# A change to a kernel

A Trainium2 kernel in raw Bass. Each change is traced through the code before it is run; then its result is given, and at the end why.

## The inputs

From the reference program:

~~~python
D_MODEL = 2048
BATCH = 1
SEQ = 256
DEPTH = 1
DEC_BATCH = 8
DEC_SEQ = 8
PAST_LEN = 256
PAGE_SIZE = 128
MIX_WIDTH = D_MODEL
ATTN_WIDTH = MIX_WIDTH // 2
POOL_WIDTH = MIX_WIDTH - ATTN_WIDTH
N_HEADS = 8
HEAD_DIM = ATTN_WIDTH // (2 * N_HEADS)
V_DIM = 2 * HEAD_DIM
ROT_DIM = HEAD_DIM // 4
ROPE_THETA = 500000.0
POOL_WINDOWS = (2, 4, 8, 16)
N_POOL_GROUPS = len(POOL_WINDOWS)
POOL_GROUP_WIDTH = POOL_WIDTH // N_POOL_GROUPS
POOL_HIST = max(POOL_WINDOWS) - 1
IN_WIDTH = 3 * ATTN_WIDTH + POOL_WIDTH
D_FF = 4 * D_MODEL
N_MOD = 6
Q_BLOCK = 128
EPS = 1e-6
kernel_name = "hymba_diffattn_pool_decoder_step"
_drawn_inputs = setup_inputs
def setup_inputs(seed: int = 0) -> dict:
    key = jax.random.key(seed)
    ks = jax.random.split(key, 28)
    n_pages = PAST_LEN // PAGE_SIZE
    n_used = DEC_BATCH * n_pages
    n_phys = (n_used * 5) // 4
    def nrm(k, shape, s):
        return jax.random.normal(k, shape, jnp.float32) * s
    def gain(k, shape):
        return 1.0 + 0.05 * jax.random.normal(k, shape, jnp.float32)
    page_table = jax.random.permutation(ks[7], n_phys)[:n_used].reshape(DEC_BATCH, n_pages).astype(jnp.int32)
    return {
        "x_prompt": nrm(ks[0], (BATCH, SEQ, D_MODEL), 1.0),
        "x_sample": nrm(ks[1], (DEC_BATCH, DEC_SEQ, D_MODEL), 1.0),
        "cache_k": nrm(ks[2], (DEPTH, n_phys, PAGE_SIZE, N_HEADS, 2 * HEAD_DIM), 1.0),
        "cache_v": nrm(ks[3], (DEPTH, n_phys, PAGE_SIZE, N_HEADS, V_DIM), 1.0),
        "state_pool": nrm(ks[4], (DEPTH, DEC_BATCH, POOL_HIST, POOL_WIDTH), 1.0),
        "page_table": page_table,
        "c_prompt": nrm(ks[5], (BATCH, D_MODEL), 1.0),
        "c_sample": nrm(ks[6], (DEC_BATCH, D_MODEL), 1.0),
        "w_ada": nrm(ks[8], (DEPTH, D_MODEL, N_MOD * D_MODEL), 0.5 * D_MODEL ** -0.5),
        "b_ada": nrm(ks[9], (DEPTH, N_MOD * D_MODEL), 0.01),
        "g_pre_mix": gain(ks[10], (DEPTH, D_MODEL)),
        "w_in": nrm(ks[11], (DEPTH, D_MODEL, IN_WIDTH), D_MODEL ** -0.5),
        "lambda_q1": nrm(ks[12], (DEPTH, HEAD_DIM), 0.1),
        "lambda_k1": nrm(ks[13], (DEPTH, HEAD_DIM), 0.1),
        "lambda_q2": nrm(ks[14], (DEPTH, HEAD_DIM), 0.1),
        "lambda_k2": nrm(ks[15], (DEPTH, HEAD_DIM), 0.1),
        "g_subln": gain(ks[16], (DEPTH, V_DIM)),
        "w_pool": nrm(ks[17], (DEPTH, N_POOL_GROUPS, POOL_GROUP_WIDTH, POOL_GROUP_WIDTH), POOL_GROUP_WIDTH ** -0.5),
        "pool_scale": gain(ks[18], (DEPTH, POOL_WIDTH)),
        "w_out": nrm(ks[19], (DEPTH, MIX_WIDTH, D_MODEL), MIX_WIDTH ** -0.5),
        "g_post_mix": gain(ks[20], (DEPTH, D_MODEL)),
        "g_pre_ffn": gain(ks[21], (DEPTH, D_MODEL)),
        "w_ff1": nrm(ks[22], (DEPTH, D_MODEL, D_FF), D_MODEL ** -0.5),
        "w_ff2": nrm(ks[23], (DEPTH, D_FF, D_MODEL), D_FF ** -0.5),
        "g_post_ffn": gain(ks[24], (DEPTH, D_MODEL)),
    }
def setup_inputs(seed=0):
    import zlib
    import numpy as np
    out = dict(_drawn_inputs(seed))
    spreads = {}
    factors = {'b_ada': 3.722,
     'lambda_q1': 4.184,
     'lambda_q2': 189.112,
     'lambda_k2': 3.123,
     'g_subln': 5.7,
     'pool_scale': 5.326,
     'g_post_mix': 3.906,
     'g_pre_ffn': 3.647,
     'g_post_ffn': 4.078}
    for name, (base, spread) in spreads.items():
        noise = np.random.default_rng([zlib.crc32(name.encode()), seed]).standard_normal(out[name].shape)
        drawn = base * np.exp(spread * noise) if base else spread * noise
        out[name] = __import__('jax').numpy.asarray(drawn.astype(out[name].dtype))
    for name, factor in factors.items():
        out[name] = (out[name] * factor).astype(out[name].dtype)
    return out
~~~

## The kernel

This version passes the check below. Parts that the changes do not touch are left out, as marked.

~~~python
import concourse.bass as bass
from concourse import mybir
import numpy as np
P = 128
D = 2048
KT = D // P
NP_, NS = 256, 64
T = NP_ + NS
SEQS, STEPS = 8, 8
NSEQ = 1 + SEQS
HEADS, HD = 8, 64
PAST, PAGE, PAGES = 256, 128, 2
# ... lines 13 to 17 left out
SCALE = HD ** -0.5
EPS = 1e-6
# ... lines 20 to 28 stand in the diff
TOKENS = [0, 128, 192]
PARTED = 12
PAIRS = KT // 2
UNITS = [(0, 1), (1, 2)] + [(2 * g, 2 * g + 2) for g in range(1, PAIRS)]
Q_C4 = QUARTERS
# ... lines 34 to 40 stand in the diff
C_ID, C_DIAG = 0, 128
C_NEWMASK, C_M0, C_M1 = 256, 512, 513
C_FIX, C_END = 514, 578
G_PRE_MIX, G_POST_MIX, G_PRE_FFN, G_POST_FFN, G_POOL, G_SUB, G_END = 0, 16, 32, 48, 64, 72, 73
class Steps:
    def __init__(self, eng, sem):
        self.eng, self.sem, self.base, self.n = eng, sem, 0, 0
    def mark(self, instruction):
        instruction.then_inc(self.sem, 1)
        self.n += 1
    def wait(self):
        self.eng.wait_ge(self.sem, self.base + self.n)
    def then(self, instruction):
        self.mark(instruction)
        self.wait()
    def enter(self, i, per):
        self.start, self.per = self.base + self.n, per
        self.base, self.n = self.start + i * per, 0
    def leave(self, turns):
        assert self.n == self.per, self.n
        self.base, self.n = self.start + turns * self.per, 0
def decoder_step(nc, stream, x_cm, c_cm, kc, vc, table_pg, state_cm, w_pool, bias, gains, lam4, trig, consts,
# ... lines 63 to 65 left out
    ds = bass.ds
# ... lines 67 to 78 left out
    w_hi = [own(f"w_hi{q}", [P, 1024], f32r) for q in range(4)]
    w_lo = [own(f"w_lo{q}", [P, 1024], f32r) for q in range(4)]
    R_H = region(2 * KT * T * 4)
    h_hi, h_lo = at("h_hi", [P, KT, T], f32r, R_H), at("h_lo", [P, KT, T], f32r, R_H + KT * T * 4)
    pool_w = at("pool_w", [P, POOL_GROUPS, 2, 256], f32, R_H)
    x_scaled, m_scaled = at("x_scaled", [P, KT, T], f32, R_H), at("m_scaled", [P, KT, T], f32, R_H + KT * T * 4)
    R_C = region(2 * KT * T * 4)
    m_hi, m_lo = at("m_hi", [P, KT, T], f32r, R_C), at("m_lo", [P, KT, T], f32r, R_C + KT * T * 4)
    v_cm = at("v_cm", [P, HEADS, T], f32, R_C)
# ... lines 88 to 90 left out
    squares = at("squares", [P, KT, T], f32, R_C)
    normed = at("normed", [P, KT, T], f32, R_C + KT * T * 4)
# ... lines 93 to 103 left out
    q_cm, k_cm = back[:, 0:HEADS, :], back[:, HEADS:KT, :]
# ... lines 105 to 109 left out
    R_S = region(5120)
# ... lines 111 to 117 left out
    pair = [at(f"pair{n}", [P, 2, T], f32, R_S + n * 2 * T * 4) for n in range(2)]
    relu = [at(f"relu{n}", [P, T], f32, R_S + n * T * 4) for n in range(2)]
    relu2 = [at(f"relu2{n}", [P, T], f32, R_S + (2 + n) * T * 4) for n in range(2)]
    R_T = region(3 * T * 4)
    cos_sin = at("cos_sin", [P, 2, T], f32, R_T)
    rstd = at("rstd", [P, T], f32, R_T + 2 * T * 4)
# ... lines 124 to 126 left out
    mod = own("mod", [P, 24, 4, NSEQ])
    gate = own("gate", [P, KT, NSEQ])
    scale2 = own("scale2", [P, KT, NSEQ])
    tab = own("tab", [P, C_END])
    gain = own("gain", [P, G_END])
# ... lines 132 to 150 left out
    QUARTER_BANKS = [bank[0], bank[1], bank[3], bank[7]]
# ... lines 152 to 155 left out
    def S(name):
        return nc.alloc_semaphore(name)
    raw_loaded = [[S(f"raw_loaded{s}_{h}") for h in range(2)] for s in range(4)]
    slot_used = [S(f"slot_used{s}") for s in range(4)]
    half_free = S("half_free")
# ... lines 161 to 167 stand in the diff
    parts_summed, parts_copied = S("parts_summed"), S("parts_copied")
    squared, meaned, rooted, normed_s, rstd_s = S("squared"), S("meaned"), S("rooted"), S("normed_s"), S("rstd_s")
    ada_copied, sel_done, mod_done = S("ada_copied"), S("sel_done"), S("mod_done")
    part_turned, part_done = S("part_turned"), S("part_done")
    gate_done, mod_sum = S("gate_done"), S("mod_sum")
    prompt_mod, sample_mod, h_hi_s, h_ready = S("prompt_mod"), S("sample_mod"), S("h_hi_s"), S("h_ready")
# ... lines 174 to 201 left out
    def use_of(use, off):
        return off % 4, use + off // 4
# ... lines 204 to 228 stand in the diff
        k = ap9.shape[1]
        return ap9[:, :, 1:NSEQ].unsqueeze(2).to_broadcast([P, k, STEPS, SEQS])
    def mod_of(first_block):
        return mod[:, first_block:first_block + 4, :, :].rearrange("p b t s -> p (b t) s")
    GATE1, SCALE2, SHIFT2, GATE2 = 8, 12, 16, 20
    def wait_piece(eng, n):
        who = PIECES[n][0]
        eng.wait_ge(x_dve if who == "dve" else x_pool, sum(1 for p in PIECES[:n + 1] if p[0] == who))
# ... lines 237 to 240 left out
    def out_next(t, j):
        if j < 3:
            return OUT_C4 + t, out_use(t), SUPER[j + 1], j + 1
        return (OUT_C4 + t + 1, out_use(t + 1), SUPER[0], 0) if t + 1 < OUT_GROUPS else first_chunk(0)
    block = nc.Block()
# ... lines 246 to 251 stand in the diff
                for h in range(2):
                    half = slice(h * 1024, (h + 1) * 1024)
                    sp.dma_start(raw[s][:, half], stream[ds(4 * i + s, 1), :, half].rearrange("a p n -> p (a n)")).then_inc(
                        raw_loaded[s][h], 16)
        for n, (_, first, end) in enumerate(PIECES):
            wait_piece(sp, n)
            sp.dma_start(y_out[:, first:end, :], x[:, first:end, :]).then_inc(y_stored, 16)
        sp.wait_ge(y_stored, 16 * len(PIECES))
    @block.scalar
    def _(act):
# ... lines 262 to 278 stand in the diff
        def root(src, need_mean, width):
            act.wait_ge(meaned, need_mean)
            act.activation(rstd[:, :], src, ACT.Sqrt, bias=eps, scale=1.0 / width).then_inc(rooted, 1)
        def ada_copy(nb, use, off):
            slot, u = use_of(use, off)
            act.wait_ge(slot_used[slot], 2 * u + 4)
            act.wait_ge(sel_done, nb + 1)
            act.activation(ada_rows[:, :], ADA[:, :], ACT.Copy).then_inc(ada_copied, 1)
        def hi_half(c4, use, off, j, h):
            slot, u = use_of(use, off)
            act.wait_ge(raw_loaded[slot][h], 16 * (u + 1))
            act.wait_ge(half_free, 8 * c4 + (2 * j + h + 1))
            act.activation(w_hi[2 * (j % 2) + h][:, :], raw[slot][:, h * 1024:(h + 1) * 1024], ACT.Copy).then_inc(
                hi_ready, 1)
        def block4(c4, use, offs, following, evac, t):
            for j in range(4):
                if j < 3:
                    nxt = (c4, use, offs[j + 1], j + 1)
                else:
                    nxt = following
                if nxt is not None:
                    for h in range(2):
                        hi_half(*nxt, h)
                wait_chunk(act, c4, j)
# ... lines 303 to 334 stand in the diff
            done = fill_ada(f)[1]
            if done is not None and done < PARTED:
                ada_copy(done, fill(f)[1], fill(f)[2] - 1)
        def evac_fill(f):
            c4, _, _, j = fill(f)
# ... lines 340 to 452 left out
        def evac_out(c4, j, t):
            n = 4 * t + j
            act.wait_ge(sq_summed, n + 1)
            act.activation(out_sq[j % 2][:, :], bank[j % 2][:, 0:T], ACT.Square).then_inc(out_squared, 1)
            act.wait_ge(sample_gated, n + 1)
            freed(act.activation(back[:, n, 0:NP_], bank[j % 2][:, 0:NP_], ACT.Copy, scale=gate[:, n, 0:1]), j)
            act.wait_ge(bank_free[j % 2], 2 * c4 + (BANK_LEAD + j // 2 + 2))
            act.wait_ge(gated_summed, n)
            act.activation(gated_sq[:, :], back[:, n, :], ACT.Square).then_inc(gated_squared, 1)
        def ffn_first(g):
# ... lines 463 to 469 stand in the diff
                for h in range(2):
                    hi_half(*out_next(t, j), h)
# ... lines 472 to 480 left out
        act.activation(root_t, SQ_SUMS, ACT.Sqrt, bias=eps, scale=1.0 / KT).then_inc(rooted, 1)
        scale_m(KT - 1)
        act.wait_ge(total_done, 1)
        act.activation(root_t, total_t, ACT.Sqrt, bias=eps, scale=1.0 / KT).then_inc(rooted, 1)
        shift = mod_of(SHIFT2)
# ... lines 486 to 531 left out
        def mlp_group(g, following, first=False, last=False):
# ... lines 533 to 550 left out
        mlp_group(0, ffn_first(1), first=True)
# ... lines 552 to 555 left out
        act.activation(root_t, LAST_SUMS, ACT.Sqrt, bias=eps, scale=1.0 / KT).then_inc(rooted, 1)
# ... lines 557 to 559 left out
    def _(dve):
        mine = Steps(dve, dstep)
# ... lines 562 to 582 left out
        mine.mark(dve.tensor_scalar(gain[:, G_SUB:G_SUB + 1], gain[:, G_SUB:G_SUB + 1], 1.0 - LAM_INIT, None, ALU.mult))
        def invert_root(turn):
# ... lines 585 to 593 stand in the diff
            dve.tensor_reduce(out, MODT[:, :].rearrange("p (t k s) -> p t s k", t=4, k=4)[:, :, 0:NSEQ, :], AX.X,
                              ALU.add).then_inc(mod_sum, 1)
            dve.wait_ge(mod_sum, nb + 1)
            dve.tensor_tensor(out, out,
                              ada_bias[:, ds(nb, 1), :].rearrange("p a t -> p (a t)").unsqueeze(2).to_broadcast(
                                  [P, 4, NSEQ]), ALU.add).then_inc(mod_done, 1)
        def mod_part(p, use, off):
            slot, u = use_of(use, off)
# ... lines 602 to 607 left out
        def lo_half(c4, use, off, j, h):
            slot, u = use_of(use, off)
            dve.wait_ge(hi_ready, 8 * c4 + (2 * j + h + 1))
            q = 2 * (j % 2) + h
            dve.tensor_tensor(w_lo[q][:, :], raw[slot][:, h * 1024:(h + 1) * 1024], w_hi[q][:, :],
                              ALU.subtract).then_inc(slot_used[slot], 1)
        def block4(c4, use, offs, following, evac, t):
            for j in range(4):
                nxt = (c4, use, offs[j + 1], j + 1) if j < 3 else following
                if nxt is not None:
                    for h in range(2):
                        lo_half(*nxt, h)
# ... lines 620 to 702 stand in the diff
                dve.wait_ge(roped, turn)
            mine.mark(dve.tensor_tensor(rope[2][:, :], src, cos_sin[:, 0, :], ALU.mult))
            mine.mark(dve.stream_shuffle(rope[1][:, :], src, swap))
            mine.wait()
            mine.then(dve.tensor_tensor(rope[3][:, :], rope[1][:, :], cos_sin[:, 1, :], ALU.mult))
            dve.tensor_tensor(dst, rope[2][:, :], rope[3][:, :], ALU.add).then_inc(roped, 1)
# ... lines 709 to 715 stand in the diff
        def rotate_q(f):
            if f < 8:
                wait_evac(fill(f)[0], fill(f)[3])
# ... lines 719 to 849 left out
        attn_lo(slice(4, 8), slice(0, NP_), 2)
# ... lines 851 to 863 stand in the diff
                dve.tensor_tensor(total[:, :], total[:, :], part, ALU.add).then_inc(done, 1)
# ... lines 865 to 922 left out
        shift = mod_of(SHIFT2)
# ... lines 924 to 935 left out
        def pair_gated(g):
            tiles = slice(2 * g, 2 * g + 2)
# ... lines 938 to 943 left out
        def pair_added(g):
            tiles = slice(2 * g, 2 * g + 2)
            dve.wait_ge(pair_mixed, 2 * g + 1)
            dve.tensor_tensor(mixed[:, :, :], x_scaled[:, tiles, :], mixed[:, :, :], ALU.add).then_inc(pair_mixed, 1)
        def unit_scaled(n):
            first, end = UNITS[n]
            count, at_ = end - first, first % 2
            dve.wait_ge(pair_mixed, first + 1 if n < 2 else first + 2)
# ... lines 952 to 958 stand in the diff
            part = seq_view(pair[n % 2][:, 0:count, NP_:T])
            dve.tensor_tensor(part, part, bcast_seq(shift[:, first:end, :]), ALU.add).then_inc(unit_shifted, 1)
        def unit_lo(n):
            first, end = UNITS[n]
# ... lines 963 to 965 left out
            dve.tensor_tensor(h_lo[:, first:end, :], u[:, 0:end - first, :], h_hi[:, first:end, :], ALU.subtract).then_inc(
# ... lines 967 to 1021 left out
        def mlp_group(g, following, first=False, last=False):
# ... lines 1023 to 1050 left out
                evac = evac_ff2_first
            if last:
# ... lines 1053 to 1059 stand in the diff
            block4(c4 + 7, use + 8, PLAIN, following, evac, 3)
        mlp_group(0, ffn_first(1), first=True)
# ... lines 1062 to 1068 left out
        for name, first, end in PIECES:
            if name == "dve":
                parts = PARTS[:, 0:end - first, :]
                mine.then(dve.tensor_tensor(parts, back[:, first:end, :], wide(RSTD3, end - first), ALU.mult))
                dve.tensor_tensor(x[:, first:end, :], x[:, first:end, :], parts, ALU.add).then_inc(x_dve, 1)
# ... lines 1074 to 1076 left out
    def _(pool):
        mine = Steps(pool, pstep)
        pool.dma_start(pages_sb[:, :], table_pg).then_inc(pg_loaded, 16)
        mine.then(pool.memset(k_cm, 0.0))
# ... lines 1081 to 1105 stand in the diff
        pool.wait_ge(v_stored, 16)
        pool.wait_ge(vt_evac, 6)
        def load_pages(cache, dst, b, sems):
            for pg in range(PAGES):
                n = b * PAGES + pg
                page = pool.value_load(pages_sb[0:1, n:n + 1], min_val=0, max_val=cache.shape[0] - 1)
                pool.dma_start(dst[:, b % 2, pg, :], cache[ds(page, 1), :, :].rearrange("a p n -> p (a n)")).then_inc(
# ... lines 1113 to 1166 left out
                    load_pages(vc, v_pages, b, v_loaded)
        pool_tile(7)
# ... lines 1169 to 1175 stand in the diff
            pool.tensor_tensor(seq_view(x_scaled[:, tiles, NP_:T]), seq_view(x[:, tiles, NP_:T]), bcast_seq(scale2[:, tiles, :]),
                               ALU.mult).then_inc(x_scaled_s, 1)
        for n in range(KT):
            tiles = slice(n, n + 1)
# ... lines 1180 to 1184 left out
        for name, first, end in PIECES:
# ... lines 1186 to 1190 left out
    def _(pe):
        def sum_parts(turn):
            pieces = [(4 * g, 4 * g + 4) for g in range(4)]
            n = 0
            for piece, (first, end) in enumerate(pieces):
                pe.wait_ge(squared, 4 * turn + piece + 1)
                for k in range(first, end):
                    rows = slice(n % 4 * 32, n % 4 * 32 + 32)
                    last = pe.matmul(bank[5][rows, 0:T], ones[:, 0:32], squares[:, k, :], start=(n < 4), stop=(n >= KT - 4))
                    n += 1
            last.then_inc(parts_summed, 1)
        def mean_of_parts(turn):
            pe.wait_ge(parts_copied, turn + 1)
            pe.matmul(bank[5][:, 0:T], ones[:, :], rstd[:, :], start=True, stop=True).then_inc(meaned, 1)
        def ada_chunk(nb, use, off, a):
            slot, u = use_of(use, off)
            if a == 0:
                pe.wait_ge(ada_copied, nb + 1)
            for kk in range(4):
                if kk % 2 == 0:
                    pe.wait_ge(raw_loaded[slot][kk // 2], 16 * (u + 1))
                last = pe.matmul(ADA[32 * kk:32 * kk + NSEQ, :], silu_c[:, 4 * a + kk, :],
                                 raw[slot][:, kk * 512:(kk + 1) * 512], start=(a == 0), stop=(a == 3))
            last.then_inc(slot_used[slot], 2)
# ... lines 1215 to 1228 left out
        def ada_turn(nb):
            pe.wait_ge(ada_copied, nb + 2)
            pe.wait_ge(mod_done, nb + 1)
            for t in range(4):
                last = pe.transpose(MODT[:, t * P:(t + 1) * P], ada_rows[:, t * P:(t + 1) * P], ident)
            last.then_inc(sel_done, 1)
# ... lines 1235 to 1247 left out
        def super_tile(c4, use, p, k, j, xh, xl, ready, between=None):
# ... lines 1249 to 1256 left out
        def plain4(c4, use, xh, xl, ready, between=None):
# ... lines 1258 to 1261 left out
                        between()
        pe.wait_ge(ones_set, 1)
# ... lines 1264 to 1311 stand in the diff
                    ada_chunk(nb, use, place, a)
                else:
                    k = 4 * (nb - PARTED) + a
                    ada_part_chunk(0, use, place, k, k == 0)
# ... lines 1316 to 1325 stand in the diff
                ada_turn(done)
# ... lines 1327 to 1333 stand in the diff
                pe.wait_ge(vt_evac, t - 1)
            rows = P if tile < 2 else NS
# ... lines 1336 to 1339 left out
        def scores(h):
# ... lines 1341 to 1345 left out
            for qt in range(2):
                for m in range(2):
                    rows = slice(m * HD, (m + 1) * HD)
# ... lines 1349 to 1505 left out
        def first_product(c, k, i):
            c4, _, _, j = first_chunk(c)
# ... lines 1508 to 1515 left out
        for i in range(2):
            pe.wait_ge(bank_free[i], 2 * FFN_C4 + (BANK_LEAD + 1))
        for c in range(4):
            c4, use, off, j = first_chunk(c)
            slot, u = use_of(use, off)
            for h in range(2):
                pe.wait_ge(slot_used[slot], 2 * u + (3 + h))
# ... lines 1523 to 1529 stand in the diff
                for k, i in order:
# ... lines 1531 to 1541 left out
        def hidden_wait(g):
            def wait(h, part):
                pe.wait_ge(hidden, 16 * g + (2 + 8 * h + 4 * part + 4))
# ... lines 1545 to 1550 left out
        def mlp_group(g, first=False, last=False):
# ... lines 1552 to 1564 left out
        mlp_group(0, first=True)
# ... lines 1566 to 1573 left out
def shape_tables():
    tab = np.zeros((P, C_END), np.float32)
    rows = np.arange(P)
# ... lines 1577 to 1593 left out
    for p in range(P):
        d = p % HD
        if d < rot:
            ang = (pos * inv[d % (rot // 2)]).astype(np.float32)
# ... lines 1598 to 1618 stand in the diff
        out = []
        for n in range(len(products) + len(ada)):
            out.append(products[places.index(n)] if n in places else ada.pop(0))
# ... lines 1622 to 1634 stand in the diff
        up = [chunk(w_ff1, 16 * g + n) for n in range(16)]
        if g == 0:
            up[:4] = [quarter_chunk(w_ff1, c, range(4)) for c in range(4)]
        places, blocks = [(FIRST, (20, 21)), (SUPER, (22,)), (SUPER, (23,)), (PLAIN, ())][g]
# ... lines 1639 to 1643 left out
def kernel(**inputs):
# ... lines 1645 to 1650 left out
    arrays = {
# ... lines 1652 to 1656 left out
        "table_pg": a["page_table"].reshape(1, SEQS * PAGES),
        "state_cm": np.ascontiguousarray(a["state_pool"][0].reshape(SEQS, HIST, 8, P).transpose(3, 2, 1, 0)).reshape(
# ... lines 1659 to 1665 stand in the diff
        "trig": trig,
        "consts": tab,
# ... lines 1668 to 1675 left out
    def rows(cm):
# ... lines 1677 to 1685 left out
~~~

## The check

Each version is built for the chip and then run in the instruction-level simulator with its race detector on. The run must end, and the outputs must be finite and agree with the reference within bounds. A version can fail by a data race, a semaphore race, a deadlock, NaN or inf, wrong values, a read of memory that it has not written, or a refusal by the build. The simulator fills memory that was never written with NaN and refuses most reads of bytes that still belong to an earlier tile.

## Change 1, to the kernel above

~~~diff
--- before.py
+++ after.py
@@ -20,9 +20,12 @@
 MASKED = -1e30
 GROUPS = 4
 QUARTERS, Q_GROUPS, U_GROUPS, OUT_GROUPS = 4, 2, 2, 4
-STREAM = 8 + 12 * QUARTERS + 12 * Q_GROUPS + 8 * (U_GROUPS + OUT_GROUPS) + 36 * GROUPS
+SLICES = 2 * QUARTERS
+STREAM = 4 + 12 * QUARTERS + 12 * Q_GROUPS + 12 + 8 + 8 * OUT_GROUPS + 36 * GROUPS
+SLICED = [0, 3, 6, 9]
+SLICED_ADA = [[1, 2, 4, 5], [7, 8, 10, 11]]
+NORMED = [(0, 2), (2, 4), (4, 8), (8, 12), (12, 16)]
 DENSE = [2, 5, 8, 11]
-DENSE_ADA = [[0, 1, 3, 4], [6, 7, 9, 10]]
 SUPER = [1, 3, 5, 7]
 PLAIN = [0, 1, 2, 3]
 FIRST, FIRST_ADA = [0, 5, 8, 11], [[1, 2, 3, 4], [6, 7, 9, 10]]
@@ -34,7 +37,7 @@
 U_C4 = Q_C4 + Q_GROUPS
 OUT_C4 = U_C4 + U_GROUPS
 FFN_C4 = OUT_C4 + OUT_GROUPS
-BANK_LEAD = 4 * QUARTERS - 2 * Q_C4
+BANK_LEAD = 8 * QUARTERS - 2 * Q_C4
 U_ORDER = [6, 7, 4, 5, 2, 3, 0, 1]
 PIECES = [("dve", 0, 4), ("pool", 11, 13), ("dve", 4, 8), ("pool", 13, 15), ("dve", 8, 11), ("pool", 15, KT)]
 PAIR_FILLS = [[10], [11, 12], [13, 14], [15]]
@@ -161,7 +164,8 @@
     bank_free = [S(f"bank_free{b}") for b in range(4)]
     first_done = S("first_done")
     hi_ready = S("hi_ready")
-    x_loaded, c_loaded, tables_loaded, pg_loaded = S("x_loaded"), S("c_loaded"), S("tables_loaded"), S("pg_loaded")
+    x_loaded = [S(f"x_loaded{g}") for g in range(4)]
+    c_loaded, tables_loaded, pg_loaded = S("c_loaded"), S("tables_loaded"), S("pg_loaded")
     lam_loaded, trig_loaded, sums_zeroed = S("lam_loaded"), S("trig_loaded"), S("sums_zeroed")
     ones_set, c_exped, silu_done, lam_pred, lam_summed, lam_exped = [S(n) for n in (
         "ones_set", "c_exped", "silu_done", "lam_pred", "lam_summed", "lam_exped")]
@@ -204,25 +208,24 @@
     def wait_chunk(eng, c4, j):
         eng.wait_ge(half_free, 8 * c4 + (2 * j + 6))
     def quarter_use(g):
-        return 2 + 3 * g
+        return 1 + 3 * g
     def out_use(n):
-        return 2 + 3 * (QUARTERS + Q_GROUPS) + 2 * (U_GROUPS + n)
+        return 1 + 3 * (QUARTERS + Q_GROUPS + 1) + 2 + 2 * n
     def ffn_use(g):
         if isinstance(g, int) and g == 0:
             return out_use(OUT_GROUPS)
         return out_use(OUT_GROUPS) + 1 + 9 * g
     def fill(f):
-        if f < 8:
-            return Q_C4 + f // 4, 2 + 3 * (QUARTERS + f // 4), DENSE[f % 4], f % 4
-        n = f // 4 - 2
-        return U_C4 + n, 2 + 3 * (QUARTERS + Q_GROUPS) + 2 * n, SUPER[f % 4], f % 4
+        places = DENSE if f < 12 else SUPER
+        return Q_C4 + f // 4, quarter_use(QUARTERS + f // 4), places[f % 4], f % 4
     def fill_ada(f):
         c4, use, off, j = fill(f)
-        if f < 8:
-            nb = 10 + 2 * (f // 4) + j // 2
+        if f < 12:
+            nb = 9 + 2 * (f // 4) + j // 2
             return [(nb, off - 2, 2 * (j % 2)), (nb, off - 1, 2 * (j % 2) + 1)], nb if j % 2 else None
-        nb = 14 + f // 4 - 2
-        return [(nb, off - 1, j)], nb if j == 3 else None
+        return [(15, off - 1, j)], 15 if j == 3 else None
+    def normed_by(n):
+        return sum(1 for first, _ in NORMED if first <= 2 * n)
     def seq_view(ap):
         return ap.rearrange("p k (q b) -> p k q b", b=SEQS)
     def bcast_seq(ap9):
@@ -246,6 +249,8 @@
     block.__enter__()
     @block.sync
     def _(sp):
+        for g in range(4):
+            sp.dma_start(x[:, 4 * g:4 * g + 4, :], x_cm[:, 4 * g:4 * g + 4, :]).then_inc(x_loaded[g], 16)
         with sp.Fori(0, STREAM // 4) as i:
             for s in range(4):
                 sp.wait_ge(slot_used[s], 2 * i + 2)
@@ -262,17 +267,16 @@
         mine = Steps(act, astep)
         act.dma_start(silu_c[:, :, :], c_cm).then_inc(c_loaded, 16)
         act.dma_start(lam_in[:, :], lam4).then_inc(lam_loaded, 16)
-        act.dma_start(x[:, :, :], x_cm).then_inc(x_loaded, 16)
         for dst, src in ((tab[:, :], consts), (gain[:, :], gains), (ada_bias[:, :, :], bias)):
             act.dma_start(dst, src).then_inc(tables_loaded, 16)
         act.wait_ge(c_loaded, 16)
         act.activation(c_exp[:, :, :], silu_c[:, :, :], ACT.Exp, scale=-1.0).then_inc(c_exped, 1)
         act.wait_ge(lam_summed, 1)
         act.activation(lam_e, bank[6][:, 0:2], ACT.Exp, scale=float(P)).then_inc(lam_exped, 1)
-        def square_all(src, loaded, need):
+        def square_all():
             for g in range(4):
-                act.wait_ge(loaded, need(g))
-                act.activation(squares[:, 4 * g:4 * g + 4, :], src[:, 4 * g:4 * g + 4, :], ACT.Square).then_inc(squared, 1)
+                act.wait_ge(x_loaded[g], 16)
+                act.activation(squares[:, 4 * g:4 * g + 4, :], x[:, 4 * g:4 * g + 4, :], ACT.Square).then_inc(squared, 1)
         def copy_parts(turn):
             act.wait_ge(parts_summed, turn + 1)
             act.activation(rstd[:, :], bank[5][:, 0:T], ACT.Copy).then_inc(parts_copied, 1)
@@ -303,32 +307,44 @@
                 evac(c4, j, t)
         def freed(ins, j):
             ins.then_inc(bank_free[j % 2], 1)
-        square_all(x, x_loaded, lambda g: 16)
+        square_all()
         copy_parts(0)
         root(bank[5][:, 0:T], 1, KT / 4)
+        def slice_h(n):
+            act.wait_ge(gate_done, n + 1)
+            act.wait_ge(normed_s, normed_by(n))
+            act.wait_ge(mod_done, n + 2)
+            for k in range(2):
+                tile = normed[:, 2 * n + k, 0:NP_]
+                act.activation(tile, tile, ACT.Identity, bias=mod[:, n, 2 + k, 0:1], scale=gate[:, 2 * n + k, 0:1]).then_inc(
+                    prompt_mod, 1)
+            act.wait_ge(prompt_mod, 2 * n + 2)
+            act.wait_ge(sample_mod, n + 1)
+            act.activation(h_hi[:, 2 * n:2 * n + 2, :], normed[:, 2 * n:2 * n + 2, :], ACT.Copy).then_inc(h_hi_s, 1)
         ada_copy(0, 0, 3)
-        ada_copy(1, 1, 3)
-        def h_hi_part(count, first):
-            act.wait_ge(prompt_mod, count)
-            act.wait_ge(sample_mod, count)
-            act.activation(h_hi[:, ds(first, 4), :], normed[:, ds(first, 4), :], ACT.Copy).then_inc(h_hi_s, 1)
-        h_hi_part(1, 0)
-        for h in range(2):
-            hi_half(0, quarter_use(0), DENSE[0], 0, h)
+        hi_half(0, quarter_use(0), SLICED[0], 0, 0)
+        slice_h(0)
+        hi_half(0, quarter_use(0), SLICED[0], 0, 1)
         act.dma_start(cos_sin[:, :, :], trig).then_inc(trig_loaded, 16)
-        def quarter(g, following, more):
+        def slice_chunks(n):
+            g, i = n // 2, n % 2
             use = quarter_use(g)
-            for j in range(4):
-                if j == 3 and more:
-                    h_hi_part(g + 2, 4 * g + 4)
-                nxt = (g, use, DENSE[j + 1], j + 1) if j < 3 else following
-                for h in range(2):
-                    hi_half(*nxt, h)
-                if j % 2 == 0:
-                    ada_copy(2 + 2 * g + j // 2, use, DENSE_ADA[j // 2][3])
-        with act.Fori(0, QUARTERS - 1) as g:
-            quarter(g, (g + 1, quarter_use(g + 1), DENSE[0], 0), True)
-        quarter(QUARTERS - 1, fill(0), False)
+            if n == SLICES - 1:
+                following = fill(0)
+            elif i:
+                following = (g + 1, quarter_use(g + 1), SLICED[0], 0)
+            else:
+                following = (g, use, SLICED[2], 2)
+            return (g, use, SLICED[2 * i + 1], 2 * i + 1), following
+        for n in range(SLICES):
+            second, following = slice_chunks(n)
+            for h in range(2):
+                hi_half(*second, h)
+            ada_copy(n + 1, quarter_use(n // 2), SLICED_ADA[n % 2][3])
+            hi_half(*following, 0)
+            if n + 1 < SLICES:
+                slice_h(n + 1)
+            hi_half(*following, 1)
         def hi_fill(f, h):
             hi_half(*fill(f), h)
         def ada_fill(f):
@@ -463,7 +479,7 @@
             return (FFN_C4 + 8 * g, ffn_use(g), SUPER[0], 0)
         def ffn_last():
             return (FFN_C4 + 8 * (GROUPS - 1), ffn_use(GROUPS - 1), PLAIN[0], 0)
-        act.wait_ge(gate_done, 6)
+        act.wait_ge(gate_done, SLICES + 2)
         for t in range(OUT_GROUPS):
             for j in range(4):
                 n = 4 * t + j
@@ -585,9 +601,6 @@
             dve.wait_ge(rooted, turn + 1)
             dve.reciprocal(rstd[:, :], rstd[:, :]).then_inc(rstd_s, 1)
             dve.wait_ge(rstd_s, turn + 1)
-        def times_rstd(dst, src, g):
-            return dve.tensor_tensor(dst[:, 4 * g:4 * g + 4, :], src[:, 4 * g:4 * g + 4, :],
-                                     rstd[:, :].unsqueeze(1).to_broadcast([P, 4, T]), ALU.mult)
         def mod_add(nb):
             out = mod[:, ds(nb, 1), :, :].rearrange("p a t s -> p (a t) s")
             dve.wait_ge(sel_done, nb + 2)
@@ -620,83 +633,67 @@
                 evac(c4, j, t)
         def wait_evac(c4, j):
             dve.wait_ge(bank_free[j % 2], 2 * c4 + (BANK_LEAD + j // 2 + 2))
-        def scale_gain(first_block, g0):
-            dve.scalar_tensor_tensor(gate[:, :, :], mod_of(first_block), 1.0,
-                                     gain[:, g0:g0 + KT].unsqueeze(2).to_broadcast([P, KT, NSEQ]),
-                                     ALU.add, ALU.mult).then_inc(gate_done, 1)
         def gate_gain(first_block, g0):
             dve.tensor_tensor(gate[:, :, :], mod_of(first_block), gain[:, g0:g0 + KT].unsqueeze(2).to_broadcast(
                 [P, KT, NSEQ]), ALU.mult).then_inc(gate_done, 1)
-        def low_of_h(count, first):
-            dve.wait_ge(h_hi_s, count)
-            dve.tensor_tensor(h_lo[:, ds(first, 4), :], normed[:, ds(first, 4), :], h_hi[:, ds(first, 4), :],
+        def low_of_h(n):
+            dve.wait_ge(h_hi_s, n + 1)
+            dve.tensor_tensor(h_lo[:, 2 * n:2 * n + 2, :], normed[:, 2 * n:2 * n + 2, :], h_hi[:, 2 * n:2 * n + 2, :],
                               ALU.subtract).then_inc(h_ready, 1)
-        def scale_quarter(q):
-            tiles = ds(4 * q, 4)
-            dve.scalar_tensor_tensor(gate[:, tiles, :], mod[:, ds(2 * q, 1), :, :].rearrange("p a t s -> p (a t) s"), 1.0,
-                                     gain[:, ds(4 * q + G_PRE_MIX, 4)].unsqueeze(2).to_broadcast([P, 4, NSEQ]),
+        def slice_gate(n):
+            mod_add(n)
+            dve.wait_ge(mod_done, n + 2)
+            dve.scalar_tensor_tensor(gate[:, 2 * n:2 * n + 2, :], mod[:, n, 0:2, :], 1.0,
+                                     gain[:, G_PRE_MIX + 2 * n:G_PRE_MIX + 2 * n + 2].unsqueeze(2).to_broadcast([P, 2, NSEQ]),
                                      ALU.add, ALU.mult).then_inc(gate_done, 1)
-            dve.wait_ge(gate_done, q + 1)
-            part = normed[:, tiles, 0:NP_]
-            mine.mark(dve.tensor_tensor(part, part, gate[:, tiles, 0:1].to_broadcast([P, 4, NP_]), ALU.mult))
-        def shift_quarter(q):
-            part = normed[:, ds(4 * q, 4), 0:NP_]
-            dve.wait_ge(mod_done, 2 * q + 3)
-            mine.wait()
-            dve.tensor_tensor(part, part, mod[:, ds(2 * q + 1, 1), :, 0:1].rearrange("p a t s -> p (a t) s").to_broadcast(
-                [P, 4, NP_]), ALU.add).then_inc(prompt_mod, 1)
+        def times_rstd(first, end):
+            dve.tensor_tensor(normed[:, first:end, :], x[:, first:end, :],
+                              rstd[:, :].unsqueeze(1).to_broadcast([P, end - first, T]), ALU.mult).then_inc(normed_s, 1)
         invert_root(0)
-        mod_add(0)
-        times_rstd(normed, x, 0).then_inc(normed_s, 1)
-        dve.wait_ge(normed_s, 1)
-        dve.wait_ge(mod_done, 2)
-        scale_quarter(0)
-        mod_add(1)
-        shift_quarter(0)
-        low_of_h(1, 0)
-        for h in range(2):
-            lo_half(0, quarter_use(0), DENSE[0], 0, h)
-        for g in range(1, 4):
-            times_rstd(normed, x, g).then_inc(normed_s, 1)
-        dve.wait_ge(normed_s, 4)
+        for first, end in NORMED[:3]:
+            times_rstd(first, end)
+        slice_gate(0)
+        lo_half(0, quarter_use(0), SLICED[0], 0, 0)
+        low_of_h(0)
+        lo_half(0, quarter_use(0), SLICED[0], 0, 1)
+        for first, end in NORMED[3:]:
+            times_rstd(first, end)
+        dve.wait_ge(normed_s, len(NORMED))
         dve.wait_ge(sums_zeroed, 2)
-        def sum_tiles(g, j, h):
-            for i in range(2):
-                if i == 0:
-                    dve.wait_ge(first_done, 8 * g + (2 * j + h + 1))
+        def sum_tiles(n, jj, h):
+            half = 4 * n + 2 * jj + h
+            for i in range(4):
+                if i < 3:
+                    dve.wait_ge(first_done, 3 * half + i + 1)
                 else:
-                    dve.wait_ge(half_free, 8 * g + (2 * j + h + 5))
-                n, b = 4 * (j % 2) + 2 * h + i, 2 * h + i
-                tile = v_cm[:, n, :] if j < 2 else k_cm[:, n, :]
-                dve.tensor_tensor(tile, QUARTER_BANKS[b][:, 0:T], tile, ALU.add).then_inc(bank_free[b], 1)
-        def quarter(g, following, more):
+                    dve.wait_ge(half_free, half + 5)
+                tile = (v_cm, k_cm)[jj][:, 4 * h + i, :]
+                dve.tensor_tensor(tile, QUARTER_BANKS[i][:, 0:T], tile, ALU.add).then_inc(bank_free[i], 1)
+        def slice_chunks(n):
+            g, i = n // 2, n % 2
             use = quarter_use(g)
-            for j in range(4):
-                nxt = (g, use, DENSE[j + 1], j + 1) if j < 3 else following
-                if j == 3:
-                    mod_add(3 + 2 * g)
-                    if more:
-                        shift_quarter(g + 1)
-                    sum_tiles(g, j, 0)
-                    if more:
-                        low_of_h(g + 2, 4 * g + 4)
-                lo_half(*nxt, 0)
-                if j < 3:
-                    lo_half(*nxt, 1)
-                    sum_tiles(g, j, 0)
-                sum_tiles(g, j, 1)
-                if j == 3:
-                    lo_half(*nxt, 1)
-                if j == 1:
-                    mod_add(2 + 2 * g)
-                if j == 2 and more:
-                    dve.wait_ge(mod_done, 2 * g + 4)
-                    scale_quarter(g + 1)
-        with dve.Fori(0, QUARTERS - 1) as g:
-            mine.enter(g, 1)
-            quarter(g, (g + 1, quarter_use(g + 1), DENSE[0], 0), True)
-        mine.leave(QUARTERS - 1)
-        quarter(QUARTERS - 1, fill(0), False)
+            if n == SLICES - 1:
+                following = fill(0)
+            elif i:
+                following = (g + 1, quarter_use(g + 1), SLICED[0], 0)
+            else:
+                following = (g, use, SLICED[2], 2)
+            return (g, use, SLICED[2 * i + 1], 2 * i + 1), following
+        for n in range(SLICES):
+            second, following = slice_chunks(n)
+            for h in range(2):
+                lo_half(*second, h)
+                sum_tiles(n, 0, h)
+            if n + 1 < SLICES:
+                slice_gate(n + 1)
+            else:
+                mod_add(n + 1)
+            lo_half(*following, 0)
+            sum_tiles(n, 1, 0)
+            if n + 1 < SLICES:
+                low_of_h(n + 1)
+            sum_tiles(n, 1, 1)
+            lo_half(*following, 1)
         swap = list(range(8, 16)) + list(range(8)) + list(range(16, 32))
         def rotate(src, dst, turn):
             if turn:
@@ -709,7 +706,7 @@
         def rotate_k(f):
             if f == 0:
                 for b in range(4):
-                    dve.wait_ge(bank_free[b], 4 * QUARTERS + 1)
+                    dve.wait_ge(bank_free[b], 4 * SLICES + 1)
                 dve.wait_ge(trig_loaded, 16)
             if f < 8:
                 rotate(k_cm[:, f, :], k_cm[:, f, :], 2 * f)
@@ -851,13 +848,14 @@
         for n in range(3, 8):
             pool_lo(n)
         dve.wait_ge(mod_done, GATE1 + 5)
-        dve.wait_ge(sample_mod, 4)
+        dve.wait_ge(sample_mod, SLICES)
+        dve.wait_ge(prompt_mod, 2 * SLICES)
         gate_gain(GATE1, G_POST_MIX)
         dve.wait_ge(part_done, 1)
         dve.scalar_tensor_tensor(scale2[:, :, :], mod_of(SCALE2), 1.0,
                                  gain[:, G_PRE_FFN:G_PRE_FFN + KT].unsqueeze(2).to_broadcast([P, KT, NSEQ]),
                                  ALU.add, ALU.mult).then_inc(gate_done, 1)
-        dve.wait_ge(gate_done, 6)
+        dve.wait_ge(gate_done, SLICES + 2)
         def add_to(total, part, n, done, before=0):
             if n:
                 dve.wait_ge(done, before + n)
@@ -952,7 +950,7 @@
             if n == 0:
                 dve.wait_ge(rstd2_wide, 1)
             if n > 1:
-                dve.wait_ge(h_ready, 4 + n - 1)
+                dve.wait_ge(h_ready, SLICES + n - 1)
             u = pair[n % 2][:, 0:count, :]
             dve.tensor_tensor(u, mixed[:, at_:at_ + count, :], wide(RSTD2, count), ALU.mult).then_inc(unit_done, 1)
             dve.wait_ge(unit_done, n + 1)
@@ -1053,7 +1051,7 @@
                 evac = evac_last
                 dve.wait_ge(part_done, 3)
                 gate_gain(GATE2, G_POST_FFN)
-                dve.wait_ge(gate_done, 7)
+                dve.wait_ge(gate_done, SLICES + 3)
                 mine.then(dve.memset(sq_sum[:, :], 0.0))
             with dve.Fori(0, 3) as t:
                 block4(c4 + 4 + t, use + 5 + t, PLAIN, (c4 + 5 + t, use + 6 + t, 0, 0), evac, t)
@@ -1081,25 +1079,23 @@
         pool.memset(small[:, 29:30], 0.0).then_inc(sums_zeroed, 1)
         pool.wait_ge(meaned, 1)
         pool.memset(v_cm[:, :, :], 0.0).then_inc(sums_zeroed, 1)
-        def modulate_part(count, gates, g, shift):
-            pool.wait_ge(gate_done, gates)
-            pool.wait_ge(normed_s, count)
-            tiles = slice(4 * g, 4 * g + 4)
-            part = seq_view(normed[:, tiles, NP_:T])
-            mine.then(pool.tensor_tensor(part, part, bcast_seq(gate[:, tiles, :]), ALU.mult))
-            pool.wait_ge(mod_done, 2 * g + 3)
-            pool.tensor_tensor(part, part, bcast_seq(shift), ALU.add).then_inc(sample_mod, 1)
-        modulate_part(1, 1, 0, mod[:, 1, :, :])
-        for g in range(1, 4):
-            modulate_part(g + 1, g + 1, g, mod[:, 2 * g + 1, :, :])
-        pool.wait_ge(normed_s, 4)
+        def modulate_slice(n):
+            pool.wait_ge(gate_done, n + 1)
+            pool.wait_ge(normed_s, normed_by(n))
+            pool.wait_ge(mod_done, n + 2)
+            part = seq_view(normed[:, 2 * n:2 * n + 2, NP_:T])
+            mine.then(pool.tensor_tensor(part, part, bcast_seq(gate[:, 2 * n:2 * n + 2, :]), ALU.mult))
+            pool.tensor_tensor(part, part, bcast_seq(mod[:, n, 2:4, :]), ALU.add).then_inc(sample_mod, 1)
+        for n in range(SLICES):
+            modulate_slice(n)
+        pool.wait_ge(normed_s, len(NORMED))
         mine.then(pool.memset(u_p[:, :, 0:HIST], 0.0))
         pool.wait_ge(roped, 2)
         pool.dma_start(u_s[:, :, 0:HIST * SEQS], state_cm).then_inc(state_loaded, 16)
         pool.wait_ge(state_loaded, 16)
         pool.memset(small[:, 30:31], 0.0).then_inc(hist_set, 1)
         for b in range(4):
-            pool.wait_ge(bank_free[b], 4 * QUARTERS + 1)
+            pool.wait_ge(bank_free[b], 4 * SLICES + 1)
         pool.wait_ge(roped, 4)
         pool.dma_start(v_out, v_cm[:, :, :]).then_inc(v_stored, 16)
         pool.wait_ge(pg_loaded, 16)
@@ -1169,7 +1165,7 @@
         pool.wait_ge(y_done, 8)
         pool.wait_ge(dpv_done, 4)
         pool.dma_start(x[:, :, :], x_cm).then_inc(x_again, 16)
-        pool.wait_ge(gate_done, 6)
+        pool.wait_ge(gate_done, SLICES + 2)
         pool.wait_ge(x_again, 16)
         for g in range(4):
             tiles = slice(4 * g, 4 * g + 4)
@@ -1264,48 +1260,42 @@
         pe.wait_ge(lam_pred, 1)
         pe.matmul(bank[6][:, 0:2], ones[0:HD, :], lam_pr[:, :], start=True, stop=True).then_inc(lam_summed, 1)
         pe.wait_ge(silu_done, 1)
-        for a in range(3):
+        sum_parts(0)
+        mean_of_parts(0)
+        for a in range(4):
             ada_chunk(0, 0, a, a)
-        sum_parts(0)
-        ada_chunk(0, 0, 3, 3)
-        mean_of_parts(0)
         pe.wait_ge(tables_loaded, 48)
         ada_turn(0)
-        for a in range(4):
-            ada_chunk(1, 1, a, a)
-        ada_turn(1)
         def h_wait(h, part):
-            pe.wait_ge(h_ready, 2 * h + (part + 1))
-        def first_ada(g, use, pair):
-            ada_chunk(2 + 2 * g + pair // 2, use, DENSE_ADA[pair // 2][2 * (pair % 2)], 2 * (pair % 2))
-        first_ada(0, quarter_use(0), 0)
+            pe.wait_ge(h_ready, SLICES)
         with pe.Fori(0, QUARTERS) as g:
             use = quarter_use(g)
-            for j in range(4):
-                a = 2 * (j % 2) + 1
-                ada_chunk(2 + 2 * g + j // 2, use, DENSE_ADA[j // 2][a], a)
-                if j == 0:
-                    pe.wait_ge(h_ready, g + 1)
-                slot, u = use_of(use, DENSE[j])
-                for h in range(2):
-                    pe.wait_ge(slot_used[slot], 2 * u + (3 + h))
-                    q = 2 * (j % 2) + h
-                    for i in range(2):
-                        pe.wait_ge(bank_free[2 * h + i], 4 * g + (j + 1))
-                        for k in range(4):
-                            for n, (w, v) in enumerate(((w_hi, h_hi), (w_hi, h_lo), (w_lo, h_hi))):
-                                last = pe.matmul(QUARTER_BANKS[2 * h + i][:, 0:T], w[q][:, (4 * i + k) * P:(4 * i + k + 1) * P],
-                                                 v[:, ds(4 * g + k, 1), :].rearrange("p a t -> p (a t)"),
-                                                 start=(k == 0 and n == 0), stop=(k == 3 and n == 2))
-                        last.then_inc(half_free if i else first_done, 1)
-                        if j == 3 and h == 0 and i == 0:
-                            ada_turn(3 + 2 * g)
-                    if h == 0 and j < 3:
-                        first_ada(g, use, j + 1)
-                    elif h == 0:
-                        first_ada(g + 1, use + 3, 0)
-                if j == 1:
-                    ada_turn(2 + 2 * g)
+            def slice_tiles(i, jj, h, tiles):
+                j = 2 * i + jj
+                slot, u = use_of(use, SLICED[j])
+                q = 2 * (j % 2) + h
+                pe.wait_ge(slot_used[slot], 2 * u + (3 + h))
+                for b in tiles:
+                    pe.wait_ge(bank_free[b], 8 * g + (2 * j + h + 1))
+                    for k in range(2):
+                        for n, (w, v) in enumerate(((w_hi, h_hi), (w_hi, h_lo), (w_lo, h_hi))):
+                            last = pe.matmul(QUARTER_BANKS[b][:, 0:T], w[q][:, (2 * b + k) * P:(2 * b + k + 1) * P],
+                                             v[:, ds(4 * g + (2 * i + k), 1), :].rearrange("p a t -> p (a t)"),
+                                             start=(k == 0 and n == 0), stop=(k == 1 and n == 2))
+                    last.then_inc(first_done if b < 3 else half_free, 1)
+            for i in range(2):
+                nb, places = 2 * g + (i + 1), SLICED_ADA[i]
+                ada_chunk(nb, use, places[0], 0)
+                pe.wait_ge(h_ready, 2 * g + (i + 1))
+                slice_tiles(i, 0, 0, range(4))
+                ada_chunk(nb, use, places[1], 1)
+                ada_chunk(nb, use, places[2], 2)
+                slice_tiles(i, 0, 1, range(2))
+                ada_chunk(nb, use, places[3], 3)
+                slice_tiles(i, 0, 1, range(2, 4))
+                ada_turn(nb)
+                slice_tiles(i, 1, 0, range(4))
+                slice_tiles(i, 1, 1, range(4))
         def fill_half(f, h):
             def chunk_of(nb, use, place, a):
                 if nb < PARTED:
@@ -1316,10 +1306,10 @@
             c4, use, off, j = fill(f)
             adas, done = fill_ada(f)
             if h == 0:
-                for nb, place, a in adas[-1:]:
+                for nb, place, a in adas if f == 0 else adas[-1:]:
                     chunk_of(nb, use, place, a)
             product_half(c4, use, off, j, h, h_hi, h_lo, h_wait)
-            if h == 0 and f + 1 < 8:
+            if h == 0 and f + 1 < 12:
                 nb, place, a = fill_ada(f + 1)[0][0]
                 chunk_of(nb, fill(f + 1)[1], place, a)
             if h == 1 and done is not None and done < PARTED:
@@ -1327,7 +1317,7 @@
         for h in range(2):
             fill_half(0, h)
         for b in range(4):
-            pe.wait_ge(bank_free[b], 4 * QUARTERS + 1)
+            pe.wait_ge(bank_free[b], 4 * SLICES + 1)
         for t in range(6):
             tile, half = t // 2, t % 2
             if t >= 2:
@@ -1523,7 +1513,7 @@
             for n, (first, end) in enumerate(UNITS):
                 if first // 4 != c:
                     continue
-                pe.wait_ge(h_ready, 4 + n + 1)
+                pe.wait_ge(h_ready, SLICES + n + 1)
                 order = [(k, i) for k in range(first, end) for i in range(4)]
                 if n == len(UNITS) - 1:
                     order = [(k, i) for i in range(4) for k in range(first, end)]
@@ -1598,21 +1588,26 @@
             trig[p, 0] = np.cos(ang)
             trig[p, 1] = np.sin(ang) * (-1.0 if d < rot // 2 else 1.0)
     return tab, trig
-ADA_ORDER = [(1 - n % 2, n // 2) for n in range(8)] + [(part, n) for part in (2, 4, 3, 5) for n in range(4)]
+MOD_TILES = [[(part, 2 * n + k) for part in (1, 0) for k in range(2)] for n in range(SLICES)]
+MOD_TILES += [[(part, 4 * n + k) for k in range(4)] for part in (2, 4, 3, 5) for n in range(4)]
 def weight_stream(w_ada, w_in, w_out, w_ff1, w_ff2):
     def ada_block(nb):
-        part, column = ADA_ORDER[nb]
         if nb >= PARTED:
-            rows = w_ada[column * 512:column * 512 + 512, part * D:(part + 1) * D].reshape(4, P, KT, 4, 32)
+            part, first = MOD_TILES[nb][0]
+            rows = w_ada[first * P:first * P + 512, part * D:(part + 1) * D].reshape(4, P, KT, 4, 32)
             return [rows[a].transpose(0, 2, 1, 3).reshape(P, 2048) for a in range(4)]
-        first = part * D + column * 512
-        part = w_ada[:, first:first + 512].reshape(4, 4, P, 512)
+        columns = np.concatenate([w_ada[:, part * D + tile * P:part * D + (tile + 1) * P] for part, tile in MOD_TILES[nb]], axis=1)
+        part = columns.reshape(4, 4, P, 512)
         return [part[a].transpose(1, 0, 2).reshape(P, 2048) for a in range(4)]
     def chunk(w, col, row=0):
         return w[row:row + D, col * P:(col + 1) * P].reshape(KT, P, P).transpose(1, 0, 2).reshape(P, 2048)
     def quarter_chunk(w, g, tiles):
         rows = w[g * 512:(g + 1) * 512]
         return np.concatenate([rows[:, c * P:(c + 1) * P].reshape(4, P, P).transpose(1, 0, 2).reshape(P, 512)
+                               for c in tiles], axis=1)
+    def slice_chunk(w, n, tiles):
+        rows = w[n * 256:(n + 1) * 256]
+        return np.concatenate([rows[:, c * P:(c + 1) * P].reshape(2, P, P).transpose(1, 0, 2).reshape(P, 256)
                                for c in tiles], axis=1)
     def place(products, places, blocks):
         ada = [c for nb in blocks for c in ada_block(nb)]
@@ -1622,13 +1617,14 @@
         return out
     first_q, first_k, first_v, first_u = 0, 8, 16, 24
     vk = [first_v + n for n in range(8)] + [first_k + n for n in range(8)]
-    chunks = ada_block(0) + ada_block(1)
+    chunks = ada_block(0)
     for g in range(QUARTERS):
-        chunks += place([quarter_chunk(w_in, g, vk[4 * j:4 * j + 4]) for j in range(4)], DENSE, (2 + 2 * g, 3 + 2 * g))
+        products = [slice_chunk(w_in, 2 * g + i, vk[8 * jj:8 * jj + 8]) for i in range(2) for jj in range(2)]
+        chunks += place(products, SLICED, (2 * g + 1, 2 * g + 2))
     for n in range(Q_GROUPS):
-        chunks += place([chunk(w_in, first_q + 4 * n + j) for j in range(4)], DENSE, (10 + 2 * n, 11 + 2 * n))
+        chunks += place([chunk(w_in, first_q + 4 * n + j) for j in range(4)], DENSE, (9 + 2 * n, 10 + 2 * n))
     for n in range(U_GROUPS):
-        chunks += place([chunk(w_in, first_u + U_ORDER[4 * n + j]) for j in range(4)], SUPER, (14 + n,))
+        chunks += place([chunk(w_in, first_u + U_ORDER[4 * n + j]) for j in range(4)], *((DENSE, (13, 14)), (SUPER, (15,)))[n])
     for n in range(OUT_GROUPS):
         chunks += place([chunk(w_out, 4 * n + j) for j in range(4)], SUPER, (16 + n,))
     for g in range(GROUPS):
@@ -1659,7 +1655,8 @@
             P, 8, HIST * SEQS),
         "w_pool": np.ascontiguousarray(a["w_pool"][0].reshape(POOL_GROUPS, 2, P, 256).transpose(2, 0, 1, 3)),
         "bias": np.ascontiguousarray(
-            a["b_ada"][0].reshape(6, 4, 4, P)[[p for p, _ in ADA_ORDER], [n for _, n in ADA_ORDER]].transpose(2, 0, 1)),
+            a["b_ada"][0].reshape(6, KT, P)[[[p for p, _ in b] for b in MOD_TILES], [[n for _, n in b] for b in MOD_TILES]].transpose(
+                2, 0, 1)),
         "gains": np.ascontiguousarray(np.concatenate(
             [a[n][0].reshape(-1, P) for n in ("g_pre_mix", "g_post_mix", "g_pre_ffn", "g_post_ffn", "pool_scale", "g_subln")]).T),
         "lam4": np.ascontiguousarray(np.stack([a[n][0] for n in ("lambda_q1", "lambda_q2", "lambda_k1", "lambda_k2")], 1)),
~~~

### Trace

1. Hunks in order.
- Constants: STREAM, SLICES, SLICED, SLICED_ADA, NORMED; DENSE_ADA goes; BANK_LEAD becomes 24.
- x_loaded becomes four semaphores, and the load of x moves from act to sp.
- quarter_use, out_use, fill and fill_ada renumber the chunks.
- act: square_all per group, slice_h on normed/gate/mod/h_hi, unrolled slices.
- dve: slice_gate, low_of_h, sum_tiles over four banks, unrolled slices; waits on bank_free, gate_done, sample_mod, prompt_mod and h_ready recounted.
- pool: modulate_slice.
- pe: sum_parts moves before the ada chunks, slice_tiles, fill_half ranges.
- Host: MOD_TILES, slice_chunk, stream order, bias.

2. Does the stream still number its chunks alike on both sides? STREAM is 4+48+24+12+8+32+144 = 272, the old total. `quarter_use(g)` is 1+3g, so chunk 4+12g. fill(12) gives use 22, chunk 88 = 4+48+24+12. out_use(0) = 1+21+2 = 24, chunk 96. The host emits one ada block, four quarters of 12, two Q groups of 12, then U groups of 12 and 8. They agree.

3. Are the places right? SLICED is 0,3,6,9; the ada chunks fill 1,2,4,5 and 7,8,10,11. place receives blocks (2g+1, 2g+2); pe uses `nb = 2 * g + (i + 1)`, act copies n+1 at SLICED_ADA[n%2][3], and dve adds n+1. In fills, f=0..11 gives blocks 9..14, two chunks each, and 12..15 gives block 15. fill_half(0,0) runs both of its chunks because nothing prefetched one; f+1 up to 11 prefetches the first. No chunk is missed or used twice.

4. Data layout. slice_chunk holds eight tiles of 256 columns; half h holds tiles 4h..4h+3, and pe reads `(2 * b + k) * P` against h tile 4g+2i+k. Row block n*256 is tiles 2n, 2n+1. sum_tiles puts bank i of half h into v_cm (jj=0) or k_cm (jj=1) at 4h+i, matching vk. MOD_TILES[n] is scale 2n, 2n+1, then shift 2n, 2n+1: slice_gate reads mod[n,0:2], slice_h reads 2+k, pool reads 2:4. Blocks 8..11 are part 2, and 12..15 part 4, as GATE1 and SCALE2 expect. For blocks from PARTED on, first*P equals the old column*512. Bias is [24,4,P] transposed to [P,24,4].

5. Counts of half_free. Each half posts one half_free (b=3) and three first_done. The old sum wait 8g+2j+h+5 implies four credits at the start. The new wait `half + 5`, with half=4n+2jj+h, is the same count; a quarter still gives 8. hi_half for half m needs m+1, so half m-4 is finished; w_hi and w_lo rotate with period four.

6. bank_free. Every bank gets one sum per half: 32, plus one credit, 33 = 4*SLICES+1. pe waits 8g+2j+h+1: half 0 needs 1, half 13 needs 14, half 31 needs 32. For fill(0) wait_evac needs 8+24+0+2 = 34, one past 33. FFN waits use BANK_LEAD and move with it.
Is the read-modify-write of v_cm ordered between slices? pe rewrites bank i only after the earlier sums post bank_free, and dve waits for that matmul; the chain closes it.

7. Does the start hang? sp loads x, then the stream. act squares after x_loaded[g]; pe runs sum_parts(0), then mean_of_parts(0) after parts_copied; act's root waits for meaned 1, and pe then runs the four ada chunks, whose loads do not depend on act. ada_copy(0) needs slot_used 4; ada_turn(0) needs that copy and credit one of mod_done. dve: invert_root, three times_rstd, slice_gate(0) on sel_done 2. act: hi half 0, then slice_h(0) on gate_done 1, normed_s 1, mod_done 2, sample_mod 1 from pool. dve low_of_h(0) follows lo half 0. No cycle.

8. Middle trip, n=3 (g=1, i=1). pe: ada block 4 chunk 0, h_ready 4, half 12, two ada chunks, two banks of half 13, the last ada chunk, the other banks, ada_turn(4). act: second halves 14 and 15 need half_free 15 and 16, thus halves 10 and 11, of the former slice. Then ada_copy(4); pe's last ada chunk does not need later act work. hi of half 16 needs half 12; slice_h(4) needs dve's slice_gate(4), which follows sums of halves 12 and 13 and ada_turn(4). dve then does lo of half 16, sum 14, and low_of_h(4) after act's copy. hi half 17 needs half 13. Every wait points backwards.
Loads are issued in order: position 12 needs positions 8 and earlier consumed; 8 is an ada chunk read before ada_turn, and position 6's second lo came at the end of the former slice.

9. Last trip, n=7: following is fill(0), use 13, place 2, chunk 54. sp must first issue 52 and 53, which reuse the slots of 48 (ada, place 8) and 49 (second chunk, both lo halves early). Half 32 needs half_free 33, meaning half 28 done. act skips slice_h; dve does mod_add(8). ada block 9 needs ada_copied 10, from the copy of block 8. It goes through.

10. Races on normed and gate. normed_by gives 1,2,3,3,4,4,5,5, each covering tiles 2n and 2n+1. act writes columns 0:256, pool columns 256:320; both wait for gate_done n+1 and mod_done n+2. act's copy waits for prompt_mod 2n+2 and sample_mod n+1, and dve waits for h_hi_s n+1. gate is overwritten by gate_gain only after `dve.wait_ge(prompt_mod, 2 * SLICES)` and sample_mod 8, so act's pointer reads are over. v_cm shares R_C with squares; pool's memset waits for meaned 1, after all squares were read. pool's memset of u_p keeps a wait for every times_rstd, now five.

11. Are the operands legal? The Trainium skill's ScalarE page states that ACTIVATE computes func(scale*in+bias) and accepts [128,1] per-partition pointers for both; slice_h's two operands have that shape. sum_tiles has one PSUM input, within the PSUM page's limit of one per VectorE instruction. pool touches only SBUF.

12. Final counters. gate_done is 8, then 9, 10 and 11; the waits say SLICES+2 and SLICES+3. h_ready units continue from 8. mod_done 13 still follows block 11. Hidden lines (unit_lo's wait, dve's fill turns, any other use of first_done) cannot be checked; those turns would need to call fill_ada rather than fixed numbers.

13. Weighing: no fault found in the printed lines. The riskiest new access is act's in-place scale and shift reading gate, closed against overwriting by the prompt_mod 2*SLICES wait. A stale count in a hidden line is the remaining risk. The forecast is a pass.

Verdict before the run: it passes the check (chance of passing: 82 in 100).

### Result

The version deadlocked.

~~~text
DeadlockException: Deadlock detected!
simulate(): machine quiescent with 28 timeline(s) still parked — deadlock:
  core 0 I-12437: parked on SemWait { wait: SyncWait { sync_type: semaphore, id: 108, ant_name: Some("slot_used0"), wait_mode: sem_ge_reg, wait_value: None, wait_reg: Some("SP_tmp_138") }, receive_overhead_ns: 0 }
  core 0 I-2926: parked on SemWait { wait: SyncWait { sync_type: semaphore, id: 118, ant_name: Some("hi_ready"), wait_mode: sem_ge_imm, wait_value: Some(65), wait_reg: None }, receive_overhead_ns: 7 }
  core 0 I-5536: parked on SemWait { wait: SyncWait { sync_type: semaphore, id: 114, ant_name: Some("bank_free1"), wait_mode: sem_ge_imm, wait_value: Some(41), wait_reg: None }, receive_overhead_ns: 35 }
[cut]
~~~

## Trying a fix

The message, which is cut, parks the stream loop on `slot_used0`, one wait on `hi_ready` 65 and one on `bank_free1` 41. In `lo_half`, 65 is 8*8+1: chunk 8, j 0, half 0, the first output product; `ACT` has not delivered that half. It lies one past the last fill, so hidden lines likely prefetch it as `fill(16)`. The old formula gave use 2+18+4 = 24, equal to `out_use(0)`. The merged line in `fill` gives `quarter_use(8)` = 25, stream chunk 101 instead of 97, because the last U group has eight chunks, not twelve. `hi_half` then awaits a load that sits behind unconsumed chunk 96. `fill` must continue with `out_use`; mending it there serves both engines. `fill_ada` likewise froze the block number at 15.

~~~diff
--- before.py
+++ after.py
@@ -218,5 +218,6 @@
     def fill(f):
         places = DENSE if f < 12 else SUPER
-        return Q_C4 + f // 4, quarter_use(QUARTERS + f // 4), places[f % 4], f % 4
+        use = quarter_use(QUARTERS + f // 4) if f < 16 else out_use(f // 4 - 4)
+        return Q_C4 + f // 4, use, places[f % 4], f % 4
     def fill_ada(f):
         c4, use, off, j = fill(f)
@@ -224,5 +225,6 @@
             nb = 9 + 2 * (f // 4) + j // 2
             return [(nb, off - 2, 2 * (j % 2)), (nb, off - 1, 2 * (j % 2) + 1)], nb if j % 2 else None
-        return [(15, off - 1, j)], 15 if j == 3 else None
+        nb = 12 + f // 4
+        return [(nb, off - 1, j)], nb if j == 3 else None
     def normed_by(n):
         return sum(1 for first, _ in NORMED if first <= 2 * n)
~~~

With `fill(16)` at use 24, place 1, the first output half reads chunk 97, which the loop loads into slot 1 once chunk 93 is consumed, as before the change. Fills 0 to 15 keep their uses and blocks, so nothing earlier moves. No semaphore count or buffer is added. The remaining risk is a fault behind the deadlock: a stale count in left-out lines of the output or feed-forward phases, or a race in the new slices. A pass is likely. Chance of passing: 85 in 100.

The patched version passed the check.

The run confirms that the deadlock is gone. Both hunks change results only for f of 16 or more, so a left-out line does call `fill` or `fill_ada` there, as the try guessed. Which engines call it stays unseen, and the `fill_ada` hunk, tested by no run alone, is not proven needed. The patch is a cure, not run on a chip; it adds no wait and gives up no part of the change.

## Why change 1 failed

The rule comes from the code: a semaphore wait never ends if it can be met only by a load that is itself held back by work behind that wait. `out_next` never hands out the first product of output group 0, so that place has to come from elsewhere. Before the change the second branch of `fill` counted two uses per U group, as `out_use` did, and one index past the end still landed right. A chip would hang too (not run).

The trace in hindsight. Step 2 went wrong. It tested "fill(12) gives use 22, chunk 88" and "out_use(0) = 1+21+2 = 24, chunk 96", then wrote "They agree" without testing the value of `fill` at the boundary after its last group.

The printed `out_next` would have pointed to f = 16: it yields `OUT_C4 + t, out_use(t), SUPER[j + 1]` or a later first chunk, never group 0's first. Putting 16 into `fill` gives c4 8, which equals `OUT_C4`, but a use that differs from `out_use(0)`; the patched version makes the two equal.

Steps 3 and 9 check `fill` only inside 0 to 15, so step 13's "no fault found" rests on that gap. Step 3's "No chunk is missed or used twice" is false past 15: `fill(16)` names chunk 101, which `out_next(0, 1)` also names, and chunk 97 is passed over. The numbers that decide steps 5, 6, 8 and 10 hold. Steps 12 and 13 placed the remaining risk in hidden lines; the call is hidden, but the wrong count was in the printed helper.

To carry over. When a position helper for a prefetched stream is rewritten and group lengths change, evaluate it one index past the last group, where the prefetch crosses over, and compare it with the next group's own formula.
